# A change to a kernel

A Trainium2 kernel in Tile for eight cores. Each change is traced through the code before it is run; then its result is given, and at the end why.

## The inputs

From the reference program:

~~~python
D_MODEL = 1024
BATCH = 1
SEQ = 1024
DEPTH = 1
HEAD_DIM = 64
CONV_CH = 256
CONV_WIDTH = 31
N_Q_HEADS = 12
N_KV_HEADS = 4
Q_PER_KV = N_Q_HEADS // N_KV_HEADS
NSA_WIDTH = N_Q_HEADS * HEAD_DIM
MIX_WIDTH = CONV_CH + NSA_WIDTH
KV_WIDTH = N_KV_HEADS * HEAD_DIM
CMP_LEN = 32
CMP_STRIDE = 16
CMP_HIDDEN = 256
SEL_BLOCK = 64
SEL_TOPK = 8
WINDOW = 512
Q_BLOCK = 64
N_BRANCH = 3
FORCED_BONUS = 1000.0
D_FF = -(-8 * D_MODEL // (3 * 256)) * 256
IN_COLS = 2 * CONV_CH + NSA_WIDTH + 6 * KV_WIDTH + N_BRANCH * N_Q_HEADS
EPS = 1e-6
kernel_name = "hymba_conformer_nsa_alibi_trunk"
_drawn_inputs = setup_float32
def setup_float32(seed: int = 0) -> dict:
    key = jax.random.key(0)
    ks = jax.random.split(key, 20)
    f32 = jnp.float32
    def nrm(k, shape, scale):
        return jax.random.normal(k, shape, f32) * scale
    return {
        "x": nrm(ks[0], (BATCH, SEQ, D_MODEL), 1.0),
        "attn_norm": 1.0 + nrm(ks[1], (DEPTH, D_MODEL), 0.05),
        "w_in": nrm(ks[2], (DEPTH, D_MODEL, IN_COLS), D_MODEL ** -0.5),
        "conv_w": nrm(ks[3], (DEPTH, CONV_WIDTH, CONV_CH), CONV_WIDTH ** -0.5),
        "conv_b": nrm(ks[4], (DEPTH, CONV_CH), 0.01),
        "conv_ln_g": 1.0 + nrm(ks[5], (DEPTH, CONV_CH), 0.05),
        "conv_ln_b": nrm(ks[6], (DEPTH, CONV_CH), 0.01),
        "cmp_k_pe": nrm(ks[7], (DEPTH, CMP_LEN, HEAD_DIM), 0.1),
        "cmp_k_w1": nrm(ks[8], (DEPTH, CMP_LEN, HEAD_DIM, CMP_HIDDEN), (CMP_LEN * HEAD_DIM) ** -0.5),
        "cmp_k_w2": nrm(ks[9], (DEPTH, CMP_HIDDEN, HEAD_DIM), CMP_HIDDEN ** -0.5),
        "cmp_v_pe": nrm(ks[10], (DEPTH, CMP_LEN, HEAD_DIM), 0.1),
        "cmp_v_w1": nrm(ks[11], (DEPTH, CMP_LEN, HEAD_DIM, CMP_HIDDEN), (CMP_LEN * HEAD_DIM) ** -0.5),
        "cmp_v_w2": nrm(ks[12], (DEPTH, CMP_HIDDEN, HEAD_DIM), CMP_HIDDEN ** -0.5),
        "w_out": nrm(ks[13], (DEPTH, MIX_WIDTH, D_MODEL), MIX_WIDTH ** -0.5),
        "ffn_norm": 1.0 + nrm(ks[14], (DEPTH, D_MODEL), 0.05),
        "w_gate_up": nrm(ks[15], (DEPTH, D_MODEL, 2 * D_FF), D_MODEL ** -0.5),
        "w_down": nrm(ks[16], (DEPTH, D_FF, D_MODEL), D_FF ** -0.5),
        "final_norm": 1.0 + nrm(ks[17], (D_MODEL,), 0.05),
    }
def setup_float32(seed=0):
    import zlib
    import numpy as np
    out = dict(_drawn_inputs(seed))
    spreads = {}
    factors = {'conv_b': 8.0,
     'conv_ln_g': 2.922,
     'conv_ln_b': 21.595,
     'cmp_k_pe': 38.743,
     'cmp_v_pe': 2.899}
    for name, (base, spread) in spreads.items():
        noise = np.random.default_rng([zlib.crc32(name.encode()), seed]).standard_normal(out[name].shape)
        drawn = base * np.exp(spread * noise) if base else spread * noise
        out[name] = jnp.asarray(drawn.astype(out[name].dtype))
    for name, factor in factors.items():
        out[name] = (out[name] * factor).astype(out[name].dtype)
    return out
def setup_inputs():
    return {k: jnp.asarray(v).astype(jnp.bfloat16) for k, v in setup_float32(0).items()}
~~~

## The kernel

This version passes the check below.

~~~python
import math
import numpy as np
import ml_dtypes
from concourse import mybir
import concourse.bass as bass
from concourse.libnrt import PhysicalAddress, get_dma_mask_from_physical, logical_to_physical_core_id
A = mybir.AluOpType
AF = mybir.ActivationFunctionType
AX = mybir.AxisListType
BF = mybir.dt.bfloat16
F32 = mybir.dt.float32
P = 128
D = 1024
DFF = 2816
NEG = -1e30
G8 = [list(range(8))]
NHC = 22
NCH = 11
def input_shard_spec():
    return {}
def _slopes():
    def p2(m):
        s = 2.0 ** (-8.0 / m)
        return [s ** (i + 1) for i in range(m)]
    return np.asarray(p2(8) + p2(16)[0::2][:4], dtype=np.float32)
def _bf(a):
    return np.ascontiguousarray(np.asarray(a, dtype=np.float32).astype(ml_dtypes.bfloat16))
def _tables():
    sl = _slopes().reshape(4, 3)
    hi = sl.astype(ml_dtypes.bfloat16).astype(np.float32)
    lo = sl - hi
    tq = np.zeros((4, 16, 4, 3, 128), np.float32)
    for r, v in enumerate((hi, lo, hi, lo)):
        tq[:, r] = v[:, None, :, None]
    tq[:, 4] = 1.0
    tk = np.zeros((2, 64, 8, 2, 128), np.float32)
    j = np.arange(128)
    for h in range(2):
        for a in range(8):
            kt = a - 1 + h
            if kt >= 0:
                for b in range(2):
                    tk[h, 2 * kt + b, a, :, b * 64:(b + 1) * 64] = 1.0
            else:
                tk[h, 20, a] = NEG
            tk[h, 16, a] = 128.0 * kt
            tk[h, 17, a] = 128.0 * kt
            tk[h, 18, a] = j
            tk[h, 19, a] = j
    tk = tk[:, :22]
    tkc = np.zeros((64, 64), np.float32)
    tkc[16] = 16.0 * np.arange(64)
    tkc[17] = tkc[16]
    tkc[20, 63] = NEG
    q = np.arange(128)[:, None]
    k = np.arange(128)[None, :]
    caus = np.where(k <= q, 0.0, NEG)
    edge = np.where(k > q, 0.0, NEG)
    t128 = np.zeros((128, 128 + 256 + 256), np.float32)
    t128[:, :128] = np.eye(128)
    t128[:, 128:256] = caus
    t128[:, 256:384] = edge
    t128[:, 384:512] = caus.T
    t128[:, 512:] = edge.T
    th = np.zeros((2, 128, 4 * 64 + 2 * 16), np.float32)
    n = np.arange(64)[None, :]
    jb = np.arange(16)[None, :]
    for h in range(2):
        for i in range(4):
            t = 128 * (h + 2 * i) + np.arange(128)[:, None]
            th[h, :, i * 64:(i + 1) * 64] = np.where((16 * n + 31 <= t) & (n < 63), 0.0, NEG)
            if i >= 2:
                cur = t // 64
                f = np.where((jb == 0) | (jb == cur) | (jb == cur - 1), 1000.0, 0.0)
                f = np.where(jb <= cur, f, NEG)
                th[h, :, 256 + (i - 2) * 16:256 + (i - 1) * 16] = f
    hm = np.ones((8, 32, 1), np.float32)
    hm[0] = 0.0
    return dict(tq=_bf(tq.reshape(4, 16, 1536)), tk=_bf(tk.reshape(2, 22, 2048)), tkc=_bf(tkc),
                t128=_bf(t128), th=_bf(th), hm=hm)
def kernel(tc, ins, outs):
    nc = tc.nc
    out = outs[0]
    T = {k: nc.inline_tensor(v, name="tbl_" + k) for k, v in _tables().items()}
    V, S, PE, SY, GP = nc.vector, nc.scalar, nc.tensor, nc.sync, nc.gpsimd
    a_pid = S.partition_id()
    a_half = a_pid % 2
    v_pid = V.partition_id()
    v_half = v_pid % 2
    x2d = ins["x"][0]
    win = ins["w_in"][0]
    from contextlib import ExitStack
    es = ExitStack()
    with es:
        cst = es.enter_context(tc.sbuf_pool(name="cst", bufs=1))
        ps = es.enter_context(tc.psum_pool(name="ps", bufs=1))
        def s1(shape, dt=F32):
            return ps.tile(shape, dt, name="s1", tag="s1", bufs=2, padded_shape=None)
        def s2(shape, dt=F32):
            return ps.tile(shape, dt, name="s2", tag="s2", bufs=2)
        def cv(shape, dt=F32):
            return ps.tile(shape, dt, name="cv", tag="cv", bufs=1)
        def trp(shape, dt=BF):
            return ps.tile(shape, dt, name="trp", tag="trp", bufs=2)
        def unit(tag, n, name, dt=BF):
            return cst.tile([P, n], dt, name=name, tag=tag)
        def G(i, name):
            return unit(f"G{i}", 4096, name)[:]
        wout = cst.tile([P, 8, 1024], BF, name="wout", tag="wout")
        kaug = cst.tile([P, 8, 2, 128], BF, name="kaug")
        vaug = [cst.tile([P, 8, 65], BF, name=f"vaug{b}") for b in range(2)]
        qa = [cst.tile([P, 4, 3, 128], BF, name=f"qa{b}") for b in range(2)]
        kcaug = cst.tile([P, 64], BF, name="kcaug")
        vc = cst.tile([64, 64], BF, name="vc")
        gates = cst.tile([P, 4, 9], F32, name="gates")
        t128 = cst.tile([P, 640], BF, name="t128")
        th = cst.tile([P, 288], BF, name="th")
        ident = t128[:, 0:128]
        mQ = t128[:, 128:384].rearrange("p (m k) -> p m k", m=2)
        mT = t128[:, 384:640].rearrange("p (m k) -> p m k", m=2)
        xo = cst.tile([P, D], BF, name="xo")
        cola = cst.tile([8, 128], BF, name="cola")
        colsrc = cst.tile([106, 128], BF, name="colsrc")
        gan = cst.tile([P, 8], F32, name="gan")
        cols = cst.tile([P, 106], F32, name="cols")
        mixT = cst.tile([P, 8, 128], BF, name="mixT")
        gfin = cst.tile([P, D], BF, name="gfin")
        hT = cst.tile([P, 8, 160], BF, name="hT")
        hm = cst.tile([32, 1], F32, name="hm")
        cb = cst.tile([1, 256], BF, name="cb")
        onesr = cst.tile([1, 128], BF, name="onesr")
        w2 = cst.tile([P, 2, 2, 64], BF, name="w2")
        rC = cst.tile([P, 2, 8, 64], BF, name="rC")
        sC = unit("rO", 1536, "sC")[:, 0:1024].rearrange("p (s k u) -> p s k u", s=8, k=2)
        def v3(ap, a):
            return ap.rearrange("p (a f) -> p a f", a=a)
        wB = v3(G(0, "wB"), 8)
        def cut(lo, hi, c0, c1):
            return win[lo * 128:hi * 128, c0:c1].rearrange("(k p) f -> p k f", p=P)
        S.dma_start(out=xo[:], in_=x2d[bass.ds(a_pid * 128, 128), :])
        S.dma_start(out=t128[:, 0:128], in_=T["t128"][:, 0:128])
        S.dma_start(out=cola[:], in_=ins["attn_norm"][0].rearrange("(a b) -> a b", b=128))
        for kk in range(2):
            SY.dma_start(out=wB[:, kk * 4:kk * 4 + 4, 0:256], in_=cut(kk * 4, kk * 4 + 4, 1792, 2048))
            SY.dma_start(out=wB[:, kk * 4:kk * 4 + 4, 256:512], in_=cut(kk * 4, kk * 4 + 4, 2304, 2560))
        sy_pid = SY.partition_id()
        sy_half = sy_pid % 2
        sy_g = (sy_pid >> 1).with_bounds(min_val=0, max_val=3)
        wV = v3(G(1, "wV"), 8)
        wA = v3(G(2, "wA"), 8)
        w1 = [G(3 + i, f"w1{i}").rearrange("p (j f) -> p j f", j=16) for i in range(2)]
        wC = v3(G(7, "wC"), 8)
        diag = [G(8 + i, f"diag{i}")[:, 0:31 * 128].rearrange("p (k f) -> p k f", k=31) for i in range(2)]
        wQ = v3(unit("D0", 6144, "wQ")[:], 8)
        sQ = unit("D1", 6144, "sQ")[0:64, 0:3072].rearrange("p (s r u) -> p s r u", s=8, r=3)
        rQ = unit("D2", 6144, "rQ")[0:64, 0:3072].rearrange("p (s r u) -> p s r u", s=8, r=3)
        xhh = G(10, "xhh")
        xw = [xhh[:, 1040:2064].rearrange("p (k f) -> p k f", k=2), xhh[:, 0:1040].rearrange("p (k f) -> p k f", k=2)]
        sV = xhh[:, 2064:3160].rearrange("p (s f) -> p s f", s=8)
        dsc = unit("D3", 2048, "accpcs", F32)
        rV = dsc[:, 768:1536].bitcast(BF)[:, 0:1233].rearrange("p (s f) -> p s f", s=9)
        xh, hh = xhh[0:32, 0:1024], xhh[0:32, 1024:2048]
        wg = cst.tile([P, 8, 36], BF, name="wg")
        p1 = tc.sbuf_pool(name="p1", bufs=1)
        p1p = p1.__enter__()
        ss = cst.tile([P, 2], F32, name="ss")
        zt = cst.tile([P, 128], BF, name="zt")
        V.memset(zt[:], 0.0)
        eps = cst.tile([P, 1], F32, name="eps")
        V.memset(eps[:], 1e-6)
        ones = cst.tile([P, 128], BF, name="ones")
        V.memset(ones[:], 1.0)
        scr = cst.tile([P, 2], F32, name="scr")
        S.activation(scr[:, 0:1], eps[:], AF.Sqrt)
        def warm(n, tl=None, after=None):
            if n:
                wp = tl([P, 4, 128]) if tl else ps.tile([P, 4, 128], F32, name="wp", tag="po", bufs=1)
                for _ in range(n):
                    w_ = PE.matmul(wp[:], zt[:], zt[:].unsqueeze(1).to_broadcast([P, 4, 128]), start=True, stop=True)
                    if after is not None:
                        dep(w_, after, "keep the array clocked while the exchange is under way")
        warm(13)
        GP.memset(ss[:, 1:2], 1.0)
        V.memset(kaug[64:128], 0.0)
        V.memset(kaug[96:98], 1.0)
        GP.memset(qa[0][64:128], 0.0)
        GP.memset(qa[1][64:128], 0.0)
        SY.dma_start(out=xh, in_=x2d[bass.ds((sy_pid * 128 + 992) % 1024, 32), :])
        SY.dma_start(out=hm[:], in_=T["hm"][bass.ds(sy_pid, 1)].rearrange("a p o -> (a p) o"))
        for kk in range(4):
            SY.dma_start(out=wQ[:, kk * 2:kk * 2 + 2], in_=cut(kk * 2, kk * 2 + 2, 512, 1280))
        SY.dma_start(out=kaug[64:86].rearrange("p a b c -> p (a b c)"),
                     in_=T["tk"][bass.ds(sy_half, 1)].rearrange("a p f -> (a p) f"))
        for b in (1, 0):
            SY.dma_start(out=qa[b][80:96].rearrange("p a b c -> p (a b c)"),
                         in_=T["tq"][bass.ds(sy_g, 1)].rearrange("a p f -> (a p) f"))
        gatedA = []
        for kk in range(4):
            gatedA.append(SY.dma_start(out=wA[:, kk * 2:kk * 2 + 2], in_=cut(kk * 2, kk * 2 + 2, 1280, 1792)))
        SY.dma_start(out=t128[:, 128:], in_=T["t128"][:, 128:])
        GP.dma_start(out=colsrc[44:106], in_=ins["conv_w"][0].rearrange("k (c f) -> (k c) f", f=128))
        GP.dma_start(out=colsrc[0:8], in_=ins["ffn_norm"][0].rearrange("(a b) -> a b", b=128))
        GP.dma_start(out=colsrc[8:10], in_=ins["conv_ln_g"][0].rearrange("(a b) -> a b", b=128))
        GP.dma_start(out=colsrc[10:12], in_=ins["conv_ln_b"][0].rearrange("(a b) -> a b", b=128))
        GP.dma_start(out=colsrc[12:28], in_=ins["cmp_k_pe"][0].rearrange("(a l) d -> a (l d)", l=2))
        GP.dma_start(out=colsrc[28:44], in_=ins["cmp_v_pe"][0].rearrange("(a l) d -> a (l d)", l=2))
        gatedV = []
        for kk in range(2):
            gatedV.append(SY.dma_start(out=wV[:, kk * 4:kk * 4 + 4, 0:256], in_=cut(kk * 4, kk * 4 + 4, 2048, 2304)))
            gatedV.append(SY.dma_start(out=wV[:, kk * 4:kk * 4 + 4, 256:512], in_=cut(kk * 4, kk * 4 + 4, 2560, 2816)))
        gatedV.append(SY.dma_start(out=wg[:], in_=cut(0, 8, 2816, 2852)))
        gated = []
        for i, nm in enumerate(("cmp_k_w1", "cmp_v_w1")):
            for kk in range(4):
                gated.append(SY.dma_start(out=w1[i][:, kk * 4:kk * 4 + 4],
                             in_=ins[nm][0][kk * 8:kk * 8 + 8].rearrange("(j two) d h -> (two d) j h", two=2)))
        for i, nm in enumerate(("cmp_k_w2", "cmp_v_w2")):
            SY.dma_start(out=w2[:, i], in_=ins[nm][0].rearrange("(t p) d -> p t d", p=P))
        SY.dma_start(out=th[:], in_=T["th"][bass.ds(sy_half, 1)].rearrange("a p f -> (a p) f"))
        SY.dma_start(out=kcaug[64:128], in_=T["tkc"][:, :])
        SY.dma_start(out=cb[:], in_=ins["conv_b"][:, :])
        gatedC = gated[4:]
        for kk in range(4):
            gatedC.append(SY.dma_start(out=wC[:, kk * 2:kk * 2 + 2], in_=cut(kk * 2, kk * 2 + 2, 0, 512)))
        later = []
        for kk in range(4):
            later.append(SY.dma_start(out=wout[:, 2 * kk:2 * kk + 2],
                                      in_=ins["w_out"][0][kk * 256:(kk + 1) * 256].rearrange("(k p) f -> p k f", p=P)))
        later.append(SY.dma_start(out=gfin[:], in_=ins["final_norm"][None, :].to_broadcast([P, D])))
        def dep(after, before, why):
            tc.add_manual_dep(after.ins, before.ins.name,
                              mybir.DependencyInfo(mybir.DependencyClass.Sync, mybir.DependencyReason.DATA), reason=why)
        for b in range(2):
            GP.memset(vaug[b][:, :, 64:65], 1.0)
        GP.memset(onesr[:], 1.0)
        GP.memset(vc[:], 0.0)
        GP.memset(kcaug[0:64], 0.0)
        I32 = mybir.dt.int32
        def rstd_newton(dst, var, n):
            w = cst.tile([P, 4], F32, name="nw", tag="nw", bufs=2)
            a_, t_ = w[0:n, 0:1], w[0:n, 1:2]
            V.tensor_scalar(a_, var, 1e-6, None, A.add)
            V.tensor_scalar(t_.bitcast(I32), a_.bitcast(I32), 1, None, A.logical_shift_right)
            V.tensor_scalar(dst.bitcast(I32), t_.bitcast(I32), -1, 0x5F3759DF, A.mult, A.add)
            for _ in range(3):
                V.tensor_tensor(t_, dst, dst, A.mult)
                V.tensor_tensor(t_, t_, a_, A.mult)
                V.tensor_scalar(t_, t_, -0.5, 1.5, A.mult, A.add)
                V.tensor_tensor(dst, dst, t_, A.mult)
        def rstd_of(dst, ss, n):
            S.activation(dst, ss, AF.Sqrt, scale=1.0 / D, bias=eps[0:n])
            V.reciprocal(dst, dst)
        rs = cst.tile([P, 2], F32, name="rs")
        h = p1p.tile([P, D], BF, name="h")
        sq = p1p.tile([P, D], BF, name="sq")
        S.activation(sq[:], xo[:], AF.Square, accum_out=ss[:, 0:1])
        S.activation(hh, xh, AF.Square, accum_out=ss[0:32, 1:2])
        tp = trp([P, 8])
        PE.transpose(tp[:], cola[:], ident[0:8, 0:8])
        V.tensor_copy(gan[:], tp[:])
        rstd_of(rs[:, 0:1], ss[:, 0:1], P)
        V.tensor_scalar(h[:], xo[:], rs[:, 0:1], None, A.mult)
        def transposed(dst, src, gain):
            for z, tl in enumerate((trp, s1)):
                tp = tl([P, 4, 128], BF)
                for k in range(4):
                    PE.transpose(tp[:, k], src[:, (4 * z + k) * 128:(4 * z + k + 1) * 128], ident)
                V.tensor_tensor(dst[:, 4 * z:4 * z + 4], tp[:],
                                gain[:, 4 * z:4 * z + 4].unsqueeze(2).to_broadcast([P, 4, 128]), A.mult)
        transposed(hT[:, :, 32:160], h, gan)
        warm(3)
        rstd_of(rs[0:32, 1:2], ss[0:32, 1:2], 32)
        V.tensor_scalar(hh, xh, rs[0:32, 1:2], hm[:, 0:1], A.mult, A.mult)
        S.activation(scr[0:32, 1:2], rs[0:32, 1:2], AF.Exp, scale=0.0)
        def halo():
            tp = trp([P, 8, 32])
            for k in range(8):
                PE.transpose(tp[:, k], hh[:, k * 128:(k + 1) * 128], ident[0:32, 0:32])
            V.tensor_tensor(hT[:, :, 0:32], tp[:], gan[:].unsqueeze(2).to_broadcast([P, 8, 32]), A.mult)
        def hTo(k):
            return hT[:, k, 32:160]
        sK = p1p.tile([64, 8, 2, 128], BF, name="sK")
        rK = p1p.tile([64, 9, 2, 128], BF, name="rK")
        GP.memset(rK[:, 0:1], 0.0)
        GP.memset(rV[:, 0:1], 0.0)
        def a2a(dst, src, pat, stream, **kw):
            with tc.collective(replica_groups=G8, shared_outs=[dst], sems=1, stream=stream) as cc:
                (recv,) = cc.sems
                inc = cc.remote_dma_broadcast_einops(dst, src, remote_sem=recv, **{kw.get("kind", "rearrange"): pat})
                cc.wait_inc(recv, inc, acquire=[dst])
        def evac(i, dst, src, scale=None):
            if i == 0:
                return V.tensor_copy(dst, src) if scale is None else V.tensor_scalar(dst, src, scale, None, A.mult)
            return S.copy(dst, src) if scale is None else S.activation(dst, src, AF.Copy, scale=scale)
        pks = [s1([P, 2, 128]) for _ in range(2)]
        for kk in range(2):
            for t in range(2):
                for b in range(2):
                    for k in range(4 * kk, 4 * kk + 4):
                        PE.matmul(pks[t][:, b], wB[:, k, b * 256 + t * 128:b * 256 + (t + 1) * 128], hTo(k),
                                  start=(k == 0 and b == 0), stop=(k == 7 and b == 1))
        for t in range(2):
            for gh in range(2):
                g0 = 4 * t + 2 * gh
                ke = evac(t, sK[:, g0:g0 + 2].rearrange("p h b u -> p h (b u)"),
                          pks[t][gh * 64:(gh + 1) * 64].rearrange("p b u -> p (b u)").unsqueeze(1)
                          .to_broadcast([64, 2, 256]))
        a2a(rK[:, 1:9], sK[:], "R p S b u -> S p R b u", "k")
        sQv = sQ.rearrange("p (g h) r u -> p g h r u", h=2)
        pqs = [s2([P, 3, 128]) for _ in range(2)]
        for kk in range(4):
            for z in range(2):
                for t in range(3):
                    for k in range(2 * kk, 2 * kk + 2):
                        PE.matmul(pqs[z][:, t], wQ[:, k, (3 * z + t) * 128:(3 * z + t + 1) * 128], hTo(k),
                                  start=(k == 0 and t == 0), stop=(k == 7 and t == 2))
        for z in range(2):
            for e in range(6):
                hd = 6 * z + e
                qe = evac(z, sQv[:, hd // 3, :, hd % 3, :],
                          pqs[z][(e % 2) * 64:(e % 2) * 64 + 64, e // 2].unsqueeze(1).to_broadcast([64, 2, 128]), 0.125)
        a2a(rQ, sQ, "R p S r u -> S p R r u", "q")
        mis = unit("D0", 6144, "mis")
        pcT = mis[0:64, 2048:3584].rearrange("p (a f) -> p a f", a=12)
        sO = mis[:, 3584:5120].rearrange("p (s f) -> p s f", s=8)
        halo()
        def align_q(b, e, half):
            src = rQ.rearrange("p (i h) r u -> p i h (r u)", h=2)[:, :, bass.ds(half, 1), :].rearrange("p i h f -> p (i h) f")
            (e.tensor_copy if b else e.copy)(qa[b][0:64].rearrange("p i r u -> p i (r u)"), src)
        V.tensor_copy(kaug[0:64].rearrange("p a b c -> p a (b c)"),
                      rK[:].rearrange("p a b c -> p a (b c)")[:, bass.ds(v_half, 8), :])
        align_q(1, V, v_half)
        tp = trp([P, 106])
        PE.transpose(tp[:], colsrc[:], ident[0:106, 0:106])
        V.tensor_copy(cols[:], tp[:])
        cwh = cst.tile([P, 62], F32, name="cwh")
        V.tensor_scalar(cwh[:], cols[:, 44:106], 0.5, None, A.mult)
        cwv = cwh[:].rearrange("p (k c) -> p c k", c=2)
        pcs2 = [trp([P, 2, 128], F32) for _ in range(2)]
        for kk in range(4):
            for t in range(2):
                for kind in range(2):
                    for k in range(2 * kk, 2 * kk + 2):
                        PE.matmul(pcs2[t][:, kind], wA[:, k, kind * 256 + t * 128:kind * 256 + (t + 1) * 128], hTo(k),
                                  start=(k == 0 and kind == 0), stop=(k == 7 and kind == 1))
        for t in range(2):
            pc = pcs2[t]
            pcv = pc[:].rearrange("p k (u two) -> p (k u) two", two=2)
            for gh in range(2):
                for par in range(2):
                    g0 = 4 * t + 2 * gh
                    ce = evac(1, sC[par * 64:(par + 1) * 64, g0:g0 + 2].rearrange("p h k u -> p h (k u)"),
                              pcv[gh * 64:(gh + 1) * 64, :, par].unsqueeze(1).to_broadcast([64, 2, 128]))
        a2a(rC[:], sC, "R p S k u -> S p k R u", "c")
        for xs, ev_ in ((gatedA, ke), (gatedV, qe), (gated[:4], ce)):
            for x in xs:
                dep(x, ev_, "bulk weights after the exchanges")
        def align_v(b):
            return S.copy(vaug[b][:, :, 0:64], rV[:, bass.ds(a_half, 8), b * 64:(b + 1) * 64])
        align_q(0, S, a_half)
        def align_gates():
            V.tensor_copy(gates[:], rV[:, 1:9, 128:137].rearrange("p (i h) f -> p i h f", h=2)[:, :, bass.ds(v_half, 1), :]
                          .rearrange("p i h f -> p (i h) f"))
            S.activation(gates[:], gates[:], AF.Tanh, scale=0.5)
            V.tensor_scalar(gates[:], gates[:], 0.5, 0.5, A.mult, A.add)
        gv = gates[:].rearrange("p i (r b) -> p i r b", b=3)
        p1.__exit__(None, None, None)
        def build_diags(lo, hi):
            for n_ in range(lo, hi):
                ct, k0 = n_ // 8, n_ % 8 * 4
                kn = min(4, 31 - k0)
                dep(GP.tensor_tensor(diag[ct][:, k0:k0 + kn], ident.unsqueeze(1).to_broadcast([P, kn, 128]),
                                     cwv[:, ct, k0:k0 + kn].unsqueeze(2).to_broadcast([P, kn, 128]), A.mult),
                    ce, "exchanges before the diagonals")
        wgu = [G(c, f"wgu{c}").rearrange("p (k u f) -> p k u f", k=8, u=2) for c in range(NCH)]
        atc = tc.sbuf_pool(name="at", bufs=1, reuse_waits="tile")
        at = atc.__enter__()
        def wgu_load(t, c):
            for u in range(2):
                later.append(SY.dma_start(out=t[:, :, u],
                             in_=ins["w_gate_up"][0][:, u * DFF + c * 256:u * DFF + (c + 1) * 256]
                             .rearrange("(k p) f -> p k f", p=P)))
        def proj_v():
            pg = ps.tile([P, 36], F32, name="pg", tag="po", bufs=1)
            for k in range(8):
                mm = PE.matmul(pg[:], hTo(k), wg[:, k], start=(k == 0), stop=(k == 7))
                if k == 0:
                    dep(mm, first["mm"], "scores of the first unit come first")
            yield
            sVv = sV.rearrange("p (g h) f -> p g h f", h=2)
            S.copy(sVv[:, :, :, 128:137],
                   pg[:].rearrange("p (g f) -> p g f", g=4).unsqueeze(2).to_broadcast([P, 4, 2, 9]))
            for gh in range(2):
                pv_ = s2([P, 2, 2, 64])
                for k in range(8):
                    mm = PE.matmul(pv_[:], hTo(k), wV[:, k].rearrange("p (b g f) -> p g b f", b=2, g=4)[:, 2 * gh:2 * gh + 2],
                              start=(k == 0), stop=(k == 7))
                    if k == 0:
                        dep(mm, first["mm"], "scores of the first unit come first")
                    if k == 3:
                        yield
                yield
                ve = S.copy(sVv[:, gh * 2:gh * 2 + 2, :, 0:128],
                            pv_[:].rearrange("p g b f -> p g (b f)").unsqueeze(2).to_broadcast([P, 2, 2, 128]))
            a2a(rV[:, 1:9], sV, "R p S f -> S p R f", "v")
            for x in gatedC:
                dep(x, ve, "bulk weights after the exchanges")
            build_diags(6, 16)
            yield
        first = {}
        pev = cols[:, 12:44].rearrange("p (k z j) -> p k z j", k=2, z=2)
        for z in range(2):
            dep(GP.tensor_copy(xw[z][:, :, 504 + 8 * z:512 + 8 * z], pev[:, :, z]), ce, "exchange first")
        build_diags(0, 6)
        def load_xw():
            rCf = rC[:].rearrange("p k r u -> p k (r u)")
            V.tensor_copy(xw[0][:, :, 0:504], rCf[:, :, 0:504])
            V.tensor_copy(xw[1][:, :, 0:512], rCf)
        def compress(kind):
            if kind == 0:
                load_xw()
            yield
            pH = s1([P, 2, 64])
            for t in range(2):
                for j in range(16):
                    PE.matmul(pH[:, t], w1[kind][:, j, t * 128:(t + 1) * 128],
                              xw[j // 8][:, kind, j:j + 63 * 8 + 1:8], start=(j == 0), stop=(j == 15))
                    if j == 7:
                        yield
                yield
            hp = at.tile([P, 2, 64], F32, name="hp", tag="hp", bufs=1)
            eh = at.tile([P, 2, 64], F32, name="eh", tag="eh", bufs=1)
            hs = at.tile([P, 2, 64], BF, name="hs", tag="hs", bufs=1)
            V.tensor_copy(hp[:, :, 63:64], pH[:, :, 63:64])
            V.tensor_tensor(hp[:, :, 0:63], pH[:, :, 0:63], hp[:, :, 63:64].to_broadcast([P, 2, 63]), A.add)
            S.activation(eh[:, :, 0:63], hp[:, :, 0:63], AF.Tanh, scale=0.5)
            V.scalar_tensor_tensor(hs[:, :, 0:63], eh[:, :, 0:63], 1.0, hp[:, :, 0:63], A.add, A.mult)
            yield
            pkc = s1([64, 64])
            if kind == 0:
                for t in range(2):
                    PE.matmul(pkc[:, 0:63], w2[:, 0, t], hs[:, t, 0:63], start=(t == 0), stop=(t == 1))
                S.activation(kcaug[0:64, 0:63], pkc[:, 0:63], AF.Copy, scale=0.5)
            else:
                for t in range(2):
                    PE.matmul(pkc[0:63, :], hs[:, t, 0:63], w2[:, 1, t], start=(t == 0), stop=(t == 1))
                S.activation(vc[0:63], pkc[0:63, :], AF.Copy, scale=0.5)
            yield
        yTs = []
        def conv_a():
            yT = at.tile([P, 2, 160], BF, name="yT")
            ev = at.tile([P, 2, 160], F32, name="ev")
            puw = [cv([P, 2, 160]), s2([P, 2, 160])]
            for t in range(4):
                for k in range(8):
                    PE.matmul(puw[t // 2][:, t % 2], wC[:, k, t * 128:(t + 1) * 128], hT[:, k, :],
                              start=(k == 0), stop=(k == 7))
                    if k == 3:
                        yield
                yield
            S.activation(ev[:], puw[1][:], AF.Tanh, scale=0.5)
            V.scalar_tensor_tensor(yT[:], ev[:], 1.0, puw[0][:], A.add, A.mult)
            yield
            yTs.append(yT)
        def conv_b():
            yT = yTs[0]
            pcv_ = cv([P, 256])
            for ct in range(2):
                o_ = pcv_[:, ct * 128:(ct + 1) * 128]
                for k in range(31):
                    PE.matmul(o_, yT[:, ct, 2 + k:130 + k], diag[ct][:, k], start=(k == 0), stop=False)
                    if k % 8 == 7:
                        yield
                PE.matmul(o_, onesr[:], cb[:, ct * 128:(ct + 1) * 128], start=False, stop=True)
            bst = at.tile([P, 6], F32, name="bst")
            mv = at.tile([P, 2], F32, name="mv")
            crs = at.tile([P, 1], F32, name="crs")
            V.bn_stats(bst[:], pcv_[:])
            V.bn_aggr(mv[:], bst[:])
            rstd_newton(crs[:], mv[:, 1:2], P)
            yn = at.tile([P, 256], BF, name="yn")
            V.tensor_scalar(yn[:], pcv_[:], mv[:, 0:1], crs[:, 0:1], A.subtract, A.mult)
            yTs.append(yn)
        def conv_c():
            yn = yTs[1]
            tp = trp([P, 2, 128])
            for ct in range(2):
                PE.transpose(tp[:, ct], yn[:, ct * 128:(ct + 1) * 128], ident)
            lnh = at.tile([P, 4], F32, name="lnh")
            V.tensor_scalar(lnh[:], cols[:, 8:12], 0.5, None, A.mult)
            yl = at.tile([P, 2, 128], F32, name="yl")
            ye = at.tile([P, 2, 128], F32, name="ye")
            for ct in range(2):
                V.tensor_scalar(yl[:, ct], tp[:, ct], lnh[:, ct:ct + 1], lnh[:, 2 + ct:3 + ct], A.mult, A.add)
            th_ = S.activation(ye[:], yl[:], AF.Tanh)
            V.scalar_tensor_tensor(mixT[:, 0:2], ye[:], 1.0, yl[:], A.add, A.mult)
            return th_
        acc = dsc[:, 0:768].rearrange("p (i f) -> p i f", i=4)
        pT = {}
        def tiles_of(br, i):
            return list(range(0 if br == 0 else max(0, 2 * i - 3), 2 * i + 2))
        def pass1(br, i):
            tl = tiles_of(br, i)
            nchk = (len(tl) + 3) // 4
            mx = at.tile([P, 3, 2], F32, name="mx", tag="mx", bufs=3)
            for r in range(3):
                for c in range(nchk):
                    sub = tl[c * 4:c * 4 + 4]
                    pt = s1([P, 512])
                    w = len(sub) * 128
                    masks = [(2 * i + 1, 0)] + ([(2 * i - 3, 1)] if br == 1 and 2 * i - 3 >= 0 else [])
                    masks = [(a, m) for a, m in masks if a in sub]
                    mm = PE.matmul(pt[:, 0:w], qa[br][:, i, r], kaug[:, sub[0]:sub[-1] + 1, br],
                                   start=True, stop=(not masks))
                    for mi, (a, m) in enumerate(masks):
                        o0 = (a - sub[0]) * 128
                        PE.matmul(pt[:, o0:o0 + 128], ident, mQ[:, m], start=False, stop=(mi == len(masks) - 1))
                    V.tensor_reduce(mx[:, r, c:c + 1], pt[:, 0:w], AX.X, A.max)
                    first["mm"] = mm
                    yield
            if nchk == 2:
                m1 = at.tile([P, 3], F32, name="m1", tag="m1", bufs=2)
                V.tensor_tensor(m1[:], mx[:, :, 0], mx[:, :, 1], A.max)
                m1 = m1[:]
            else:
                m1 = mx[:, :, 0]
            nm = at.tile([P, 3, 2], BF, name="nm", tag="nm", bufs=3)
            V.tensor_scalar(nm[:, :, 0], m1, -1.0, None, A.mult)
            V.scalar_tensor_tensor(nm[:, :, 1], m1, -1.0, nm[:, :, 0], A.mult, A.subtract)
            yield
            tp = trp([2, 3, 128])
            for r in range(3):
                PE.transpose(tp[:, r], nm[:, r], ident)
            S.copy(qa[br][96:98, i], tp[:])
        def pass2(br, i):
            tl = tiles_of(br, i)
            pt_ = at.tile([P, 8, 384], BF, name="pT", tag="pT", bufs=2)
            pT[(br, i)] = pt_
            for z, a in enumerate(tl):
                m = 0 if a == 2 * i + 1 else (1 if br == 1 and a == 2 * i - 3 else None)
                p2_ = s2([P, 384])
                PE.matmul(p2_[:], kaug[:, a, br], qa[br][:, i].rearrange("p r u -> p (r u)"),
                          start=True, stop=(m is None))
                if m is not None:
                    PE.matmul(p2_[:].rearrange("p (r u) -> p r u", r=3), ident,
                              mT[:, m].unsqueeze(1).to_broadcast([P, 3, 128]), start=False, stop=True)
                S.activation(pt_[:, z], p2_[:], AF.Exp)
                if z % 2:
                    yield
        def gate_bc(i, b):
            return gv[:, i, :, b]
        seen = [0] * 4
        fin = []
        def contribute(i, src, coef, last):
            seen[i] += 1
            bc = coef.unsqueeze(2).to_broadcast([P, 3, 64])
            if seen[i] == 1:
                V.tensor_tensor(acc[:, i].rearrange("p (r f) -> p r f", r=3), src, bc, A.mult)
                return
            tmp = at.tile([P, 192], F32, name="tmpo", tag="tmpo", bufs=2)
            V.tensor_tensor(tmp[:].rearrange("p (r f) -> p r f", r=3), src, bc, A.mult)
            if seen[i] == 2:
                GP.tensor_tensor(acc[:, i], acc[:, i], tmp[:], A.add)
            else:
                fin.append((V if last else GP).tensor_tensor(
                    sO.rearrange("p (i h) f -> p i h f", h=2)[:, i], tmp[:].unsqueeze(1).to_broadcast([P, 2, 192]),
                    acc[:, i].unsqueeze(1).to_broadcast([P, 2, 192]), A.add))
        def pv(br, i):
            tl = tiles_of(br, i)
            pt_ = pT[(br, i)]
            po = ps.tile([P, 3, 65], F32, name="po", tag="po", bufs=1)
            for r in range(3):
                for z, a in enumerate(tl):
                    PE.matmul(po[:, r], pt_[:, z, r * 128:(r + 1) * 128], vaug[br][:, a],
                              start=(z == 0), stop=(z == len(tl) - 1))
                yield
            cf = at.tile([P, 3], F32, name="cf", tag="cf", bufs=2)
            V.reciprocal(cf[:], po[:, :, 64])
            V.tensor_tensor(cf[:], cf[:], gate_bc(i, 1 if br == 0 else 2), A.mult)
            contribute(i, po[:, :, 0:64], cf[:], (br, i) == units[-1])
        pcbs = []
        aligned = []
        def align_vs():
            align_v(1)
            align_gates()
            last_al = align_v(0)
            aligned.append(last_al)
            for x in later:
                dep(x, last_al, "bulk loads after the first exchanges")
            yield
        def cmp_scores():
            cm = at.tile([P, 12], F32, name="cm")
            scs = []
            for hf in range(2):
                sc = (cv, s2)[hf]([P, 6, 64])
                scs.append(sc)
                for z in range(2):
                    i = hf * 2 + z
                    for r in range(3):
                        PE.matmul(sc[:, z * 3 + r], qa[1][:, i, r], kcaug[:], start=True, stop=False)
                        PE.matmul(sc[:, z * 3 + r], ident, th[:, i * 64:(i + 1) * 64], start=False, stop=True)
                    yield
                V.tensor_reduce(cm[:, hf * 6:hf * 6 + 6], sc[:], AX.X, A.max)
                yield
            V.tensor_scalar(cm[:], cm[:], -1e20, None, A.max)
            yield
            pcs = dsc[:, 768:1536].rearrange("p (a n) -> p a n", n=64)
            for hf in range(2):
                hs_ = slice(hf * 6, hf * 6 + 6)
                V.tensor_tensor(pcs[:, hs_], scs[hf][:], cm[:, hs_].unsqueeze(2).to_broadcast([P, 6, 64]), A.subtract)
                yield
            S.activation(pcs, pcs, AF.Exp)
            cs = at.tile([P, 12], F32, name="cs")
            V.tensor_reduce(cs[:], pcs, AX.X, A.add)
            yield
            V.tensor_scalar(cs[:], cs[:], 1e-30, None, A.max)
            yield
            V.reciprocal(cs[:], cs[:])
            yield
            GP.tensor_tensor(pcs, pcs, cs[:].unsqueeze(2).to_broadcast([P, 12, 64]), A.mult)
            yield
            pcb = at.tile([P, 12, 64], BF, name="pcb")
            GP.tensor_copy(pcb[:], pcs)
            yield
            pv4 = pcs.rearrange("p (i r) n -> p i r n", r=3)
            ph = at.tile([P, 2, 64], F32, name="ph")
            V.tensor_tensor(ph[:], pv4[:, 2:4, 0], pv4[:, 2:4, 1], A.add)
            yield
            V.tensor_tensor(ph[:], ph[:], pv4[:, 2:4, 2], A.add)
            yield
            imp = at.tile([P, 2, 16], F32, name="imp")
            V.tensor_reduce(imp[:], ph[:].rearrange("p i (j e) -> p i j e", e=4), AX.X, A.add)
            yield
            V.tensor_tensor(imp[:, :, 1:16], imp[:, :, 1:16], ph[:, :, 3:60:4], A.add)
            yield
            V.tensor_tensor(imp[:], imp[:], th[:, 256:288].rearrange("p (i j) -> p i j", i=2), A.add)
            yield
            t8 = at.tile([P, 2, 8], F32, name="t8")
            rep = at.tile([P, 2, 16], F32, name="rep")
            sb = at.tile([P, 2, 16], BF, name="sb")
            for i in range(2):
                V.max(t8[:, i], imp[:, i])
                V.match_replace(rep[:, i], t8[:, i], imp[:, i], -3e30)
            V.tensor_tensor(rep[:], rep[:], imp[:], A.is_equal)
            yield
            V.tensor_scalar(sb[:], rep[:], NEG, None, A.mult)
            yield
            tp = trp([16, 2, 128])
            for i in range(2):
                PE.transpose(tp[:, i], sb[:, i], ident)
            for i in range(2):
                V.tensor_copy(qa[0][64:80, 2 + i], tp[:, i].unsqueeze(1).to_broadcast([16, 3, 128]))
            pcbs.append(pcb)
        def cmp_pv():
            pcb = pcbs[0]
            for hf in range(2):
                tp = trp([64, 6, 128])
                for z in range(6):
                    PE.transpose(tp[:, z], pcb[:, hf * 6 + z], ident)
                S.copy(pcT[:, hf * 6:hf * 6 + 6], tp[:])
                yield
            for i in range(4):
                po = ps.tile([P, 3, 64], F32, name="po", tag="po", bufs=1)
                for r in range(3):
                    PE.matmul(po[:, r], pcT[:, i * 3 + r], vc[:], start=True, stop=True)
                contribute(i, po[:], gate_bc(i, 0), False)
                yield
        units = [(1, 1), (1, 2), (1, 3), (0, 1), (0, 0), (0, 3), (0, 2), (1, 0)]
        class Fill:
            def __init__(self, g):
                self.g = g
            def step(self):
                if self.g is not None:
                    try:
                        next(self.g)
                    except StopIteration:
                        self.g = None
            def drain(self):
                while self.g is not None:
                    self.step()
        NB = 8
        for c in range(NB):
            wgu_load(wgu[c], c)
        def chain(*fs):
            for f in fs:
                yield from f()
        def weave(fill, nf, *gens):
            gens = [g for g in gens if g[0] is not None]
            rnd = 0
            while gens:
                for g in list(gens):
                    if rnd < g[1]:
                        continue
                    try:
                        next(g[0])
                    except StopIteration:
                        gens.remove(g)
                for _ in range(nf):
                    fill.step()
                rnd += 1
        U = len(units)
        fc, fv = Fill(chain(proj_v, lambda: compress(0), align_vs, cmp_scores, lambda: compress(1), conv_a)), None
        weave(fc, 0, (pass1(*units[0]), 0))
        weave(fc, 0, (pass1(*units[1]), 0))
        for _ in range(6):
            fc.step()
        for ui in range(U + 1):
            if ui == 1:
                while not aligned:
                    fc.step()
            if ui == 3:
                while not pcbs:
                    fc.step()
            if ui == 6:
                fc.drain()
            weave(fc, 2,
                  (pass1(*units[ui + 2]) if ui + 2 < U else None, 0),
                  (pass2(*units[ui]) if ui < U else None, 0),
                  (pv(*units[ui - 1]) if ui >= 1 else None, 0),
                  (cmp_pv() if ui == 5 else None, 2))
        Fill(conv_b()).drain()
        rO = unit("rO", 1536, "rO")[:].rearrange("p (s f) -> p s f", s=8)
        a2a(rO, sO, "R p S f -> S p R f", "o")
        conv_tanh = conv_c()
        atc.__exit__(None, None, None)
        later.clear()
        for c in range(NB, NCH):
            wgu_load(wgu[c], c)
        wdt = []
        for c, n in ((0, 6), (1, 6), (2, 6), (3, 4)):
            wd = v3(unit(f"D{c}", n * 1024, f"wd{c}")[:], n)
            for z in range(n):
                wdt.append(wd[:, z])
            for z in range(0, n, 2):
                later.append(SY.dma_start(out=wd[:, z:z + 2],
                             in_=ins["w_down"][0][(c * 6 + z) * 128:(c * 6 + z + 2) * 128, :]
                             .rearrange("(k p) f -> p k f", p=P)))
        at = es.enter_context(tc.sbuf_pool(name="ff", bufs=1, reuse_waits="tile"))
        oc = at.tile([P, 4, 192], BF, name="oc")
        ocp = V.tensor_copy(oc[:], rO.rearrange("p (g h) f -> p g h f", h=2)[:, :, bass.ds(v_half, 1), :]
                      .rearrange("p g h f -> p (g h) f"))
        for x in later:
            dep(x, ocp, "rest of the weights after the exchange")
        ocf = oc[:].rearrange("p g f -> p (g f)")
        x2 = at.tile([P, D], F32, name="x2")
        sq2 = at.tile([P, D], BF, name="sq2")
        fs = at.tile([P, 5], F32, name="fs")
        frs = at.tile([P, 2], F32, name="frs")
        def rstd2(dst, s0, s1_):
            a_ = at.tile([P, 1], F32, name="sa", tag="sa", bufs=2)
            V.tensor_scalar(a_[:], s0, 1.0 / D, 1e-6, A.mult, A.add)
            S.activation(dst, s1_, AF.Sqrt, scale=1.0 / D, bias=a_[:])
            V.reciprocal(dst, dst)
        def preload_sqrt():
            dep(S.activation(fs[:, 4:5], eps[:], AF.Sqrt), conv_tanh, "one change of function table")
        preload_sqrt()
        x2b = at.tile([P, D], BF, name="x2b")
        rsb = at.tile([P, 128], F32, name="rsb")
        pxs = [s2([P, 512]), s2([P, 512])]
        warm(5, s1, fin[-1])
        for z, tl in enumerate((trp, s1)):
            tp = tl([P, 3, 128], BF)
            for t in range(3):
                PE.transpose(tp[:, t], ocf[:, (3 * z + t) * 128:(3 * z + t + 1) * 128], ident)
            evac(z, mixT[:, 2 + 3 * z:5 + 3 * z], tp[:])
        for f in range(2):
            for k in (2, 3, 4, 5, 6, 7, 0, 1):
                PE.matmul(pxs[f][:], mixT[:, k], wout[:, k, f * 512:(f + 1) * 512], start=(k == 2), stop=(k == 1))
            fl = slice(f * 512, (f + 1) * 512)
            V.tensor_tensor(x2b[:, fl], pxs[f][:], xo[:, fl], A.add)
            S.activation(sq2[:, fl], x2b[:, fl], AF.Square, accum_out=fs[:, f:f + 1])
            if f == 0:
                V.tensor_tensor(x2[:, fl], pxs[f][:], xo[:, fl], A.add)
        h2T = at.tile([P, 8, 128], BF, name="h2T")
        transposed(h2T[:], x2b, cols)
        wp = ps.tile([P, 512], F32, name="wp", tag="po", bufs=1)
        for _ in range(4):
            PE.matmul(wp[:], zt[:], sq2[:, 0:512], start=True, stop=True)
        rstd2(frs[:, 0:1], fs[:, 0:1], fs[:, 1:2])
        V.tensor_tensor(x2[:, 512:], pxs[1][:], xo[:, 512:], A.add)
        dg = at.tile([P, 2, 128], BF, name="dg")
        V.tensor_scalar(dg[:, 0], ident, frs[:, 0:1], None, A.mult)
        V.scalar_tensor_tensor(dg[:, 1], ident, frs[:, 0:1], dg[:, 0], A.mult, A.subtract)
        def rstd_rows():
            rb = ps.tile([P, 128], F32, name="rb", tag="po", bufs=1)
            for z in range(2):
                PE.matmul(rb[:], ones[:], dg[:, z], start=(z == 0), stop=(z == 1))
            S.copy(rsb[:], rb[:])
        act = at.tile([P, NHC, 128], BF, name="act")
        for c in range(NCH):
            pgu = s1([P, 2, 2, 128])
            for u in range(2):
                for z in range(2):
                    for k in range(8):
                        PE.matmul(pgu[:, u, z], wgu[c][:, k, u, z * 128:(z + 1) * 128], h2T[:, k],
                                  start=(k == 0), stop=(k == 7))
            if c == 0:
                rstd_rows()
            gg = at.tile([P, 4, 128], F32, name="gg", tag="gg", bufs=2)
            V.tensor_tensor(gg[:], pgu[:].rearrange("p u z t -> p (u z) t"),
                            rsb[:].unsqueeze(1).to_broadcast([P, 4, 128]), A.mult)
            S.activation(gg[:, 0:2], gg[:, 0:2], AF.Silu)
            V.tensor_tensor(act[:, 2 * c:2 * c + 2], gg[:, 2:4], gg[:, 0:2], A.mult)
        preload_src = gg
        S.activation(fs[:, 4:5], preload_src[:, 0, 0:1], AF.Sqrt, scale=0.0, bias=eps[:])
        x3 = at.tile([P, D], F32, name="x3")
        yo = x2b
        for f in range(2):
            fl = slice(f * 512, (f + 1) * 512)
            pd = s2([P, 512])
            for k in range(NHC):
                PE.matmul(pd[:], act[:, k], wdt[k][:, fl], start=(k == 0), stop=(k == NHC - 1))
            V.tensor_tensor(x3[:, fl], pd[:], x2[:, fl], A.add)
            S.activation(sq2[:, fl], x3[:, fl], AF.Square, accum_out=fs[:, 2 + f:3 + f])
            if f == 0:
                GP.tensor_tensor(x3[:, fl], x3[:, fl], gfin[:, fl], A.mult)
        rstd2(frs[:, 1:2], fs[:, 2:3], fs[:, 3:4])
        S.activation(yo[:, 0:256], x3[:, 0:256], AF.Copy, scale=frs[:, 1:2])
        V.tensor_scalar(yo[:, 256:512], x3[:, 256:512], frs[:, 1:2], None, A.mult)
        for q in range(2, 4):
            ql = slice(q * 256, (q + 1) * 256)
            V.scalar_tensor_tensor(yo[:, ql], x3[:, ql], frs[:, 1:2], gfin[:, ql], A.mult, A.mult)
        rY = wout
        rYq = [wout[:].rearrange("p k f -> p (k f)")[:, q * 2048:(q + 1) * 2048].rearrange("p (r f) -> p r f", r=8)
               for q in range(4)]
        NQ = 4
        qls = [slice(q * 256, (q + 1) * 256) for q in range(NQ)]
        with tc.collective(replica_groups=G8, shared_outs=[rY[:]], sems=NQ, stream="y") as cc:
            recv = list(cc.sems)
            for arm in tc.SwitchCoreId([mybir.EngineType.Pool]):
                me = arm.logical % 8
                node = arm.node_id_4
                def mask_of(r):
                    return get_dma_mask_from_physical(logical_to_physical_core_id(arm.logical - me + r, node),
                                                      logical_to_physical_core_id(arm.logical - me, node))
                if me == 0:
                    cc.wait_entry_barrier(synchronizes=[rY[:]])
                    for q, ql in enumerate(qls):
                        cc.wait_inc(recv[q], sum(mask_of(r).bit_count() for r in range(1, 8)), acquire=[rYq[q]])
                else:
                    root = PhysicalAddress.from_phys(logical_to_physical_core_id(arm.logical - me, node), node_id=node)
                    for q, ql in enumerate(qls):
                        cc.remote_dma(rYq[q][:, me], yo[:, ql], remote_sem=recv[q], dma_engine_mask=mask_of(me),
                                      pid=root.pnc, routing_id=root.rid)
        for q, ql in enumerate(qls):
            (SY if q % 2 == 0 else S).dma_start(out=out[0, 0:128, ql], in_=yo[:, ql])
        for q, ql in enumerate(qls):
            (SY if q % 2 == 0 else S).dma_start(out=out[0, 128:1024, ql].rearrange("(r p) f -> p r f", p=P),
                                                in_=rYq[q][:, 1:8])
~~~

## The check

Each version is built for the chip and then run in the instruction-level simulator with its race detector on. The run must end, and the outputs must be finite and agree with the reference within bounds. A version can fail by a data race, a semaphore race, a deadlock, NaN or inf, wrong values, a read of memory that it has not written, or a refusal by the build. The simulator fills memory that was never written with NaN and refuses most reads of bytes that still belong to an earlier tile. Tile gives a tile its slot at its first write; tiles of one tag take their slots in the order in which the code first writes them, while other ready work may be reordered; a deadlock over slots is found when the kernel is built. The race detector takes semaphore waits and drains, with what follows from them, as order. Queue order serves between TensorE's matmuls and transposes, except in the row-tile case below; on another engine it does not order a compute instruction's write after an earlier compute instruction's read, whatever the distance. It also counts as data races, when nothing orders them, two engines on one PSUM bank and 32-partition quadrant, reads included; two matmuls from different row tiles of one tiling mode into one bank and quadrant; and two Pool instructions in which different Q7 cores both read or both write the same 16 partitions, the cores being counted from each operand's start partition. A wait on an engine's compute instruction covers its earlier compute instructions. Most reads of SBUF or PSUM bytes last written under another tensor's name are refused, padding included.

## Change 1, to the kernel above

~~~diff
--- before.py
+++ after.py
@@ -713,11 +713,11 @@
                     fc.step()
             if ui == 6:
                 fc.drain()
-            weave(fc, 2,
+            weave(fc, 2 if ui < 3 else 1,
                   (pass1(*units[ui + 2]) if ui + 2 < U else None, 0),
                   (pass2(*units[ui]) if ui < U else None, 0),
                   (pv(*units[ui - 1]) if ui >= 1 else None, 0),
-                  (cmp_pv() if ui == 5 else None, 2))
+                  (cmp_pv() if ui == 6 else None, 0))
         Fill(conv_b()).drain()
         rO = unit("rO", 1536, "rO")[:].rearrange("p (s f) -> p s f", s=8)
         a2a(rO, sO, "R p S f -> S p R f", "o")
~~~

### Trace

1. Hunk one, first line: `weave(fc, 2, ...)` becomes `weave(fc, 2 if ui < 3 else 1, ...)`. From ui 3 the filler generator takes one step per round. This touches where in the code order PSUM tags s2 and cv and the tiles of `conv_a` are written. Second line: `cmp_pv()` moves from ui 5, start round 2, to ui 6, start round 0. This touches tags trp, `po` (bufs=1) and `tmpo` (bufs=2), the arrays `pcT`, `acc`, `sO`, and the counters `seen` and `fin`.

2. Filler rate. Does anything consume filler results too early? `if ui == 1: while not aligned` forces `vaug` and the gates. `if ui == 3: while not pcbs` forces `cmp_scores`, with its `qa[0][64:80]` writes. `if ui == 6: fc.drain()` forces `compress(1)` and `conv_a`. `vc` is therefore written before `cmp_pv` at ui 6, and `yTs` before `conv_b`. The slower rate only moves filler steps later, and none past the drain at ui 6.

3. Slots under the slower rate. `compress(1)` holds one s1 tile, `pH`, across yields while `pass1` uses the other. `pH` is read before `pkc` is written. `conv_a` holds one s2 tile and one cv tile, and `pass2` takes and frees the remaining s2 slot within each trip. No cycle appears here.

4. Counters, by hand. The pv units by ui are: ui 1 (1,1), ui 2 (1,2), ui 3 (1,3), ui 4 (0,1), ui 5 (0,0), ui 6 (0,3), ui 7 (0,2), ui 8 (1,0). On entry to ui 6, `seen` is [1,2,1,1]. Each query tile still ends at three contributions, and the last is (1,0), so `sO` would be filled completely.

5. Rounds of ui 6. `pass1` is None because 6+2 is not below 8. The generators run in list order: pass2(0,2), pv(0,3), cmp_pv.
 - Round 0: pv creates `po` and writes it for r=0; cmp_pv does hf=0 (trp, `pcT`).
 - Round 1: pv writes r=1; cmp_pv does hf=1.
 - Round 2: pv writes r=2 and yields. cmp_pv then enters `for i in range(4)`: it creates its own `po` under the same tag, writes three matmuls, and calls `contribute(0, ...)`.
 - Round 3: only now does pv run `V.reciprocal(cf[:], po[:, :, 64])` and `contribute(3, po[:, :, 0:64], ...)`; cmp_pv i=1 follows.

6. Does the single `po` slot block? `po = ps.tile(..., tag="po", bufs=1)` appears in both functions. The cmp_pv tile for i=0 gets its slot only once pv's tile is released, which needs both of pv's reads, written later in the code. Those reads sit on VectorE and depend on matmuls already issued. The scheduler may bring ready work forward, so this alone might resolve, provided that nothing else orders pv's reads after cmp_pv's work.

7. Does another tag order them? In `contribute`, `seen[i] == 1` returns early; otherwise `tmp = at.tile([P, 192], F32, name="tmpo", tag="tmpo", bufs=2)` is first written by `V.tensor_tensor(tmp..., src, bc, A.mult)`, where src is the `po` tile.
 - cmp_pv i=0: `seen[0]` goes from 1 to 2, so a tmpo is taken, and its first write reads cmp_pv's `po`.
 - pv(0,3): `seen[3]` goes from 1 to 2, so a tmpo is taken, and its first write reads pv's `po`.
 In code order, cmp_pv's tmpo is first (round 2) and pv's second (round 3). Tiles of one tag are first written in that order, even with two slots free.

8. The chain closes. The first write of pv's tmpo comes after that of cmp_pv's tmpo. The latter needs cmp_pv's `po` matmuls, which need the one po slot. That slot is freed only after pv's tmpo write has read pv's `po`. This is a cycle with no free edge. `cf` (bufs=2) does not matter, because `V.reciprocal` can run early and is not the last reader.

9. Would the old placement meet this? At ui 5, pv(0,0) contributed in round 3. cmp_pv, starting at round 2, did hf=0 in round 2, hf=1 in round 3 and i=0 in round 4, so pv's read preceded the next `po` write in the code. The offset of 2 kept them apart; start 0 removes it.

10. Remaining places. `pcT` and `sO` lie in disjoint columns of `mis`, 2048 to 3584 and 3584 to 5120. `fin[-1]` is still set by unit (1,0). No new operand or engine appears.

11. Weighing. The only fault is the slot cycle between po and tmpo. It depends on fixed code order rather than timing, and it is met when the kernel is built. The forecast is a deadlock found in scheduling.

Verdict before the run: it deadlocks (chance of passing: 5 in 100).

### Result

The version deadlocked.

~~~text
concourse.bass_interp.DeadlockException: Deadlock detected!
Tile po_1188 (needed by I-1189, InstMatmult from kernel.py::665) is waiting for a slot of tag 'po' (without tag= or offset=, a tile's tag is its name) of pool 'ps' (bufs=1); all of that tag's slots are held by po_1134.
If the tiles on a line above must be live at the same time, raise bufs= for their tag or give some of them another tag.
Core 0, ins I-1190, InstMatmult from kernel.py::665 deadlocked waiting for instruction I-1189, InstMatmult from kernel.py::665 to start in instruction I-1190
Core 0, ins I-1191, InstMatmult from kernel.py::665 deadlocked waiting for instruction I-1189, InstMatmult from kernel.py::665 to start in instruction I-1191
Core 0, ins I-1193, InstTensorTensor from kernel.py::561 deadlocked waiting for instruction I-1190, InstMatmult from kernel.py::665 to complete in instruction I-1193
Core 0, ins I-1193, InstTensorTensor from kernel.py::561 deadlocked waiting for instruction I-1189, InstMatmult from kernel.py::665 to complete in instruction I-1193
Core 0, ins I-1194, InstTensorTensor from kernel.py::563 deadlocked waiting for instruction I-1193, InstTensorTensor from kernel.py::561 to complete in instruction I-1194
Core 0, ins I-1199, InstTensorTensor from kernel.py::561 deadlocked waiting for instruction I-1193, InstTensorTensor from kernel.py::561 to start in instruction I-1199
Core 0, ins I-1200, InstTensorTensor from kernel.py::563 deadlocked waiting for instruction I-1199, InstTensorTensor from kernel.py::561 to complete in instruction I-1200
Core 0, ins I-1202, InstMatmult from kernel.py::665 deadlocked waiti
~~~

## Trying a fix

Step 8 found this cycle. po_1188, needed by matmul I-1189, is cmp_pv's tile; po_1134 is pv(0,3)'s. I-1193 is cmp_pv's tmpo write, and I-1199, pv's, waits for I-1193 to start. The message is cut. The start round 0 is the fault; 2 restores step 9's spacing.

~~~diff
--- before.py
+++ after.py
@@ -718,5 +718,5 @@
                   (pass2(*units[ui]) if ui < U else None, 0),
                   (pv(*units[ui - 1]) if ui >= 1 else None, 0),
-                  (cmp_pv() if ui == 6 else None, 0))
+                  (cmp_pv() if ui == 6 else None, 2))
         Fill(conv_b()).drain()
         rO = unit("rO", 1536, "rO")[:].rearrange("p (s f) -> p s f", s=8)
~~~

In ui 6, pv(0,3) writes its tmpo from po in round 3, while cmp_pv first writes po in round 4, so both tags follow one order. `vc` is still written before `cmp_pv`, and each query tile still reaches three contributions. The remaining risk is a second fault from the slower filler; s1, s2 and cv tiles held across yields leave no cycle on recount, so passing is very likely. Chance of passing: 94 in 100.

The patched version passed the check.

The run confirms that start round 2 cures the slot cycle, with the slower filler and `cmp_pv` at ui 6 kept; the patched version was not run on a chip. It gives up the start at round 0, so the two `hf` passes no longer share rounds 0 and 1. By the code, start 1 would also do, since pv stands before `cmp_pv` in the list and both reach round 3; no run tested it.

## Why change 1 failed

Tiles of one tag are first written in code order, and a slot is freed only by the last use of its tile, here pv's read of `po`. The deciding rule is Tile's, and the printed check states its first half. Before the change two things protected these lines: `cmp_pv` wrote its first `po` a round after pv(0,0) had contributed, and pv(0,0) raised `seen[0]` from 0 to 1, so it took no `tmpo`.

On a chip. The build stops while the instructions are being ordered, so no program exists and nothing reaches a chip.

The trace in hindsight. Steps 5 to 8 decided it: the rounds of ui 6, then the `tmpo` order closing the loop over `po`. Recounting gives `seen` as [1,2,1,1] on entry to ui 6, as step 4 has it. The patched version settles two doubts: the slower filler rate of steps 2 and 3 and the placement at ui 6 pass the check together once the start round is 2.

To carry over. When the start round of an interleaved generator moves, list by round who first writes each shared single-slot tag and who last reads it. Then check whether the last reader's own output shares another tag with the waiting generator, since code order within that tag can close a cycle.
